# A change to a kernel

A Trainium2 kernel in Tile for eight cores. Each change is traced through the code before it is run; then its result is given, and at the end why.

## The inputs

From the reference program:

~~~python
D_MODEL = 1024
BATCH = 1
SEQ = 128
DEPTH = 2
DEC_BATCH = 1
DEC_SEQ = 128
PAST_LEN = 128
GRID_W = 64
N_EVEN = (DEPTH + 1) // 2
N_ODD = DEPTH // 2
N_HEADS_A = D_MODEL // 256
HEAD_DIM_A = 64
VAL_DIM_A = 2 * HEAD_DIM_A
MIX_A = N_HEADS_A * VAL_DIM_A
QK_W = N_HEADS_A * 2 * HEAD_DIM_A
SG_GROUPS = 4
SG_CHUNK = 128
SG_DIM = (D_MODEL - MIX_A) // SG_GROUPS
MIX_B = SG_GROUPS * SG_DIM
IN_W = 2 * QK_W + MIX_A + 2 * MIX_B
POOL_WINDOWS = (2, 4, 8, 16)
POOL_DIM = D_MODEL // len(POOL_WINDOWS)
N_EXPERTS = 16
N_EXPERT_GROUPS = 4
EXPERTS_PER_GROUP = N_EXPERTS // N_EXPERT_GROUPS
TOP_K = 2
D_FF_EXPERT = D_MODEL // 2
ROPE_BASE = 10000.0
Q_BLOCK = 128
N_MOD = 6
EPS = 1e-6
kernel_name = 'hybrid_diffusion_prefix_trunk_step'
~~~

## The kernel

This version passes the check below. Parts that the changes do not touch are left out, as marked.

~~~python
import math
import numpy as np
import concourse.bass as bass
import concourse.tile as tile
from concourse import mybir
from concourse.masks import make_identity
AF = mybir.ActivationFunctionType
OP = mybir.AluOpType
BF = mybir.dt.bfloat16
F32 = mybir.dt.float32
AX = mybir.AxisListType
G8 = [list(range(8))]
EPS = 1e-6
D = 1024
PACE = 3
LAM0 = 0.8 - 0.6 * math.exp(0.0)
NEG = -1.0e30
def input_shard_spec():
    ax = ("core_a", "core_b", "hbm")
    return {
        "w_gate": (None, ax, None, None),
        "w_up": (None, ax, None, None),
        "w_down": (None, ax, None, None),
    }
def _tables():
    half, nf = 32, 16
# ... lines 27 to 60 left out
def kernel(tc, ins, outs):
    nc = tc.nc
    ET = mybir.EngineType
    def bc(ap, dim, n):
        a = ap.unsqueeze(dim)
        s = list(a.shape)
        s[dim] = n
        return a.broadcast_to(s)
    def after(inst, on):
        tc.add_manual_dep(inst.ins, on.name, mybir.DependencyInfo(mybir.DependencyClass.Sync, mybir.DependencyReason.DATA), reason="pace")
        return inst
# ... lines 72 to 83 left out
    ):
        def bank(shape, dt=F32):
            return pb.tile(shape, dt, name="b", tag="b")
        def cank(shape, dt=F32):
            return pcp.tile(shape, dt, name="c", tag="c")
        class Block:
            def __init__(self, *aps):
                self.k = 0
                self.cm = tc.collective(replica_groups=G8, shared_outs=list(aps), sems=len(aps))
                self.cc = self.cm.__enter__()
            def xchg(self, out_ap, in_ap, repeat=None, rearrange=None):
                sem = self.cc.sems[self.k]
                self.k += 1
                kw = {"repeat": repeat} if repeat else {"rearrange": rearrange}
                inc = self.cc.remote_dma_broadcast_einops(out_ap, in_ap, remote_sem=sem, **kw)
                self.cc.wait_inc(sem, inc, acquire=[out_ap])
            def close(self):
                self.cm.__exit__(None, None, None)
        AG = dict(repeat="R p f -> S p R f")
# ... lines 103 to 108 left out
        mr0 = sp.tile([128, 8, 4], F32, name="mr0")
        mr1 = sp.tile([128, 8, 8], F32, name="mr1")
        rec1 = sp.tile([128, 2, 8, 64], F32, name="rec1", tag="rec1")
        B1_ = Block(mr0[:], mr1[:], rec1[:, 0], rec1[:, 1])
        cT = sp.tile([128, 2, 8], BF, name="cT")
# ... lines 114 to 116 left out
        idf = sp.tile([128, 128], F32, name="idf")
        make_identity(nc, idf[:])
        idb = sp.tile([128, 128], BF, name="idb")
        junk = sp.tile([128, 2], F32, name="junk")
        def mark_v():
            return nc.vector.memset(junk[:, 0:1], 0.0).ins
        def mark_a():
            return nc.scalar.activation(out=junk[:, 1:2], in_=epsT[:], func=AF.Copy).ins
        epsT = sp.tile([128, 1], F32, name="epsT")
        nc.vector.memset(epsT[:], EPS)
        mhalf = sp.tile([128, 2], F32, name="mhalf")
        nc.gpsimd.memset(mhalf[:], -0.5)
        def rstd(out, in_, n):
            nc.scalar.activation(out=out, in_=in_, func=AF.Ln, scale=1.0 / n, bias=epsT[0:out.shape[0], :])
            nc.scalar.activation(out=out, in_=out, func=AF.Exp, scale=-0.5)
        def T_ln():
            nc.scalar.preload_act_table_set("natural_log_exp_and_others")
        def T_silu():
            nc.scalar.preload_act_table_set("silu_and_others")
        pidS = nc.sync.partition_id()
        xs = sp.tile([128, 2, D], BF, name="xs", tag="hF")
        nc.sync.dma_start(out=xs[:, 0, :], in_=ins["x_prompt"][0], cond=pidS < 4)
        nc.sync.dma_start(out=xs[:, 1, :], in_=ins["x_sample"][0], cond=pidS >= 4)
        wa0 = wp.tile([128, 8, 256], BF, name="wa0", tag="w4")
# ... lines 141 to 143 left out
        brow = sp.tile([1, 12 * 128], BF, name="brow", tag="brow")
        bad = ins["b_ada"]
        nc.sync.dma_start(out=brow[:, 0:256], in_=bad[0:1, bass.ds(pidS * 256, 256)])
        win = wp.tile([128, 8, 5, 128], BF, name="win", tag="w12")
        win_v = ins["w_in"][0].rearrange("(kt p) (s h c) -> p kt s h c", p=128, s=5, h=4)
        def load_win(pos):
            s = (0, 1, 2, 4, 3)[pos]
            return nc.sync.dma_start(out=win[:, :, pos, :], in_=win_v[:, :, s, bass.ds(pidS % 4, 1), :].rearrange("p k h c -> p k (h c)"))
# ... lines 152 to 155 left out
        nrow = sp.tile([40, 128], BF, name="nrow")
        n1row = sp.tile([8, 128], BF, name="n1row")
        nc.gpsimd.dma_start(out=n1row[:], in_=ins["norm1_g"][0].rearrange("(a p) -> a p", p=128))
        rows = sp.tile([1, 512], BF, name="rows")
        nc.gpsimd.dma_start(out=rows[:, 0:64], in_=ins["q_norm_g"][0:1, :])
        nc.gpsimd.dma_start(out=rows[:, 64:128], in_=ins["k_norm_g"][0:1, :])
        pc = sp.tile([128, 129], F32, name="pc")
        nc.gpsimd.dma_start(out=pc[:], in_=pc_d[bass.ds(pidP, 1), :, :].rearrange("o p c -> p (o c)"))
        ck = sp.tile([128, 128], BF, name="ck")
        ck_v = ins["cache_k"][0, 0].rearrange("s h c d -> s h (c d)")
        nc.gpsimd.dma_start(out=ck[:], in_=ck_v[:, bass.ds(hdP, 1), :].rearrange("s h e -> s (h e)"))
        sgw = sp.tile([128, 128], BF, name="sgw")
        nc.gpsimd.dma_start(out=sgw[:], in_=ins["sg_w"][0][bass.ds(hdP, 1)].rearrange("g p q -> p (g q)"))
        sgb = sp.tile([1, 128], BF, name="sgb")
        nc.sync.dma_start(out=sgb[:], in_=ins["sg_b"][0][bass.ds(pidS % 4, 1), :])
        cv = sp.tile([128, 128], BF, name="cv")
        nc.sync.dma_start(out=cv[:], in_=ins["cache_v"][0, 0][:, bass.ds(pidS % 4, 1), :].rearrange("s h e -> s (h e)"))
        ones = sp.tile([128, 128], BF, name="ones")
        nc.vector.memset(ones[:], 1.0)
        nc.vector.tensor_copy(out=idb[:], in_=idf[:])
        neg = sp.tile([1, 256], BF, name="neg")
        onz = sp.tile([1, 4], BF, name="onz")
        nc.vector.memset(onz[:, 0:2], 1.0)
        nc.vector.memset(onz[:, 2:4], 0.0)
        onf = sp.tile([1, 128], F32, name="onf")
# ... lines 181 to 184 left out
        ce = sp.tile([128, 16], F32, name="ce")
# ... lines 186 to 189 left out
        sT = sp.tile([128, 2, 2, 8], BF, name="sT")
# ... lines 191 to 193 left out
        nc.vector.tensor_tensor(out=sTv[:, 1, :], in0=ce[:], in1=sTv[:, 0, :], op=OP.subtract)
        def mod_mm(w, ncols, boff, ps=None, cts=None):
            if ps is None:
                ps = cank([128, ncols, 2, 2])
            for ct in cts or range(ncols):
                o = ps[:, ct, :, :].rearrange("p l t -> p (l t)")
                for kt in range(8):
                    nc.tensor.matmul(o, lhsT=w[:, kt, ct * 128:ct * 128 + 128], rhs=sT[:, :, :, kt], start=kt == 0, stop=False)
                nc.tensor.matmul(o, lhsT=brow[0:1, boff + ct * 128:boff + ct * 128 + 128], rhs=onz[:], start=False, stop=True)
            return ps
        def mod_ev(dst, ps):
            nc.vector.reduce_sum(out=dst.rearrange("p (c t) -> p c t", t=2), in_=ps[:].rearrange("p c l t -> p c t l"), axis=AX.X)
        for i, nm in enumerate(("lam_q1", "lam_k1", "lam_q2", "lam_k2")):
# ... lines 207 to 209 left out
        def warm(n, rhs=None, dst=None):
            w = bank([128, 512]) if dst is None else dst
            for i in range(n):
                nc.tensor.matmul(w[:, 0:512], lhsT=ones[:], rhs=ones4 if rhs is None else rhs, start=True, stop=True)
# ... lines 214 to 217 left out
        xT = sp.tile([128, 8, 128], BF, name="xT", tag="xT")
        sqx = sp.tile([128, 8, 128], BF, name="sqx", tag="sqx")
# ... lines 220 to 226 left out
        mm0 = sp.tile([128, 4], F32, name="mm0")
# ... lines 228 to 233 left out
        rs1 = sp.tile([128, 128], F32, name="rs1")
# ... lines 235 to 240 left out
        xn = sp.tile([128, 8, 128], F32, name="xn", tag="xn")
        ng0 = sp.tile([128, 8], F32, name="ng0")
        nc.vector.tensor_copy(out=ng0[:], in_=psn0[:])
        xnP = sp.tile([128, 3, 128], F32, name="xnP", tag="t1")
        nc.gpsimd.tensor_tensor(out=xnP[:], in0=xT[:, 5:8], in1=bc(rs1[:], 1, 3), op=OP.mult)
        nc.vector.tensor_tensor(out=xn[:, 0:5], in0=xT[:, 0:5], in1=bc(rs1[:], 1, 5), op=OP.mult)
        gS = sp.tile([128, 512], F32, name="gS", tag="r2")
# ... lines 248 to 252 left out
        wa0b = wp.tile([128, 8, 512], BF, name="wa0b", tag="wd11")
# ... lines 254 to 260 left out
        def paced(inst, hold=None):
            if len(bulk) >= depth[0]:
                after(inst, bulk[-depth[0]].ins)
            if hold is not None:
                after(inst, hold)
            bulk.append(inst)
        def load_gu(l, e, k0=0, k1=8, hold=None):
            if (l, e) not in wgu:
                wgu[l, e] = wp.tile([128, 8, 2, 512], BF, name=f"wgu{l}{e}", tag=f"wgu{l}{e}")
            for k in range(k0, k1, 2):
                for j, nm in enumerate(("w_gate", "w_up")):
                    paced(nc.sync.dma_start(out=wgu[l, e][:, k:k + 2, j, :], in_=ins[nm][l, e].rearrange("(kt p) f -> p kt f", p=128)[:, k:k + 2, :]), hold if k == k0 and j == 0 else None)
        def load_d(l, e, hold=None):
            wd[l, e] = wp.tile([128, 4, D], BF, name=f"wd{l}{e}", tag=f"wd{l}{e}")
            for k in range(4):
                paced(nc.sync.dma_start(out=wd[l, e][:, k], in_=ins["w_down"][l, e][k * 128:k * 128 + 128, :]), hold if k == 0 else None)
        wa1 = pw = None
        def load_wa1(k0, k1, hold=None):
            nonlocal wa1
            if wa1 is None:
                wa1 = wp.tile([128, 8, 768], BF, name="wa1", tag="wgu11")
            for k in range(k0, k1, 2):
                paced(nc.sync.dma_start(out=wa1[:, k:k + 2, :], in_=wa_v[1][:, k:k + 2, bass.ds(pidS * 768, 768)]), hold if k == k0 else None)
        def load_pw(hold=None):
            nonlocal pw
            pw = wp.tile([128, 4, 2, 256], BF, name="pw", tag="w4")
            for g in range(0, 4, 2):
                paced(nc.sync.dma_start(out=pw[:, g:g + 2], in_=ins["pool_w"][0][g:g + 2].rearrange("g (k p) c -> p g k c", p=128)), hold if g == 0 else None)
        wout = wp.tile([128, 2, D], BF, name="wout", tag="w4")
        nc.sync.dma_start(out=wout[:], in_=ins["w_out"][0].rearrange("(a h p) n -> p a h n", a=2, h=4)[:, :, bass.ds(pidS % 4, 1), :].rearrange("p a h n -> p a (h n)"))
        xr_ = sp.tile([32, D], BF, name="xr_", tag="xr_")
# ... lines 292 to 294 left out
        rwb = sp.tile([128, 8, 16], BF, name="rwb")
        nc.sync.dma_start(out=rwb[:], in_=ins["router_w"].rearrange("(a p) e -> p a e", p=128))
        rbb = sp.tile([32, 16], BF, name="rbb")
        nc.sync.dma_start(out=rbb[:], in_=ins["router_b"][:].unsqueeze(0).broadcast_to([32, 16]))
        sel = sp.tile([16, 2], F32, name="sel")
        pm = sp.tile([128, 3, 128], F32, name="pm")
# ... lines 301 to 304 left out
        ms0 = sp.tile([128, 16], F32, name="ms0")
        nc.vector.tensor_copy(out=ms0[:].unsqueeze(2), in_=mr0[:].rearrange("p r (c t) -> p (r c) t", t=2)[:, :, bass.ds(tr, 1)])
        A1 = sp.tile([128, 8], F32, name="A1")
        nc.vector.scalar_tensor_tensor(out=A1[:], in0=ms0[:, 8:16], scalar=1.0, in1=ng0[:], op0=OP.add, op1=OP.mult)
        hT = sp.tile([128, 8, 128], BF, name="hT", tag="hT")
        hL = sp.tile([128, 8, 128], BF, name="hL", tag="hL")
        hF = sp.tile([128, 8, 128], F32, name="hF", tag="hF")
# ... lines 312 to 315 left out
        def xn_(dt):
            return xn[:, dt, :] if dt < 5 else xnP[:, dt - 5, :]
        def hf_(dt):
            nc.vector.tensor_scalar(out=hF[:, dt, :], in0=xn_(dt), scalar1=A1[:, dt:dt + 1], scalar2=ms0[:, dt:dt + 1], op0=OP.mult, op1=OP.add)
        def ht_(k):
            nc.scalar.activation(out=hT[:, 2 * k:2 * k + 2, :], in_=hF[:, 2 * k:2 * k + 2, :], func=AF.Copy)
        def hl_(k, eng):
            eng.tensor_tensor(out=hL[:, 2 * k:2 * k + 2, :], in0=hF[:, 2 * k:2 * k + 2, :], in1=hT[:, 2 * k:2 * k + 2, :], op=OP.subtract)
# ... lines 324 to 331 left out
        TC = sp.tile([128, 2, 2, 64], F32, name="TC", tag="TC")
        TS = sp.tile([128, 2, 2, 64], F32, name="TS", tag="TS")
        KG = sp.tile([128, 64], F32, name="KG")
# ... lines 335 to 344 left out
        lp = sp.tile([128, 2, 64], F32, name="lp")
        nc.gpsimd.tensor_tensor(out=lp[:], in0=lvv[:, 0::2, :], in1=lvv[:, 1::2, :], op=OP.mult)
        sbg = sp.tile([128, 128], F32, name="sbg")
# ... lines 348 to 357 left out
        sq = sp.tile([128, 256], F32, name="sq", tag="sq")
        sst = sp.tile([128, 4], F32, name="sst")
        rqk = sp.tile([128, 4], F32, name="rqk")
        kn = sp.tile([128, 128], F32, name="kn")
        t1 = sp.tile([128, 256], F32, name="t1", tag="t1")
        t2 = sp.tile([128, 256], F32, name="t2", tag="t2")
        rot = sp.tile([128, 256], F32, name="rot", tag="rot")
# ... lines 365 to 377 left out
        mm1 = sp.tile([128, 8], F32, name="mm1")
# ... lines 379 to 381 left out
        gvg = sp.tile([128, 128], F32, name="gvg")
        nc.scalar.activation(out=gvg[:], in_=psv[:, 128:256], func=AF.Gelu_apprx_tanh)
        gug = sp.tile([128, 128], F32, name="gug")
        nc.scalar.activation(out=gug[:], in_=psg[:], func=AF.Gelu_apprx_tanh)
        pys = [py.tile([128, 512], F32, name=f"y{c}", tag=f"y{c}") for c in range(2)]
# ... lines 387 to 392 left out
        qT = sp.tile([128, 128], F32, name="qT")
        kT = sp.tile([128, 256], F32, name="kT")
        sgwT = sp.tile([128, 128], F32, name="sgwT")
        sgbf = sp.tile([1, 128], F32, name="sgbf")
        cvf = sp.tile([128, 128], F32, name="cvf")
        ls = sp.tile([128, 2], F32, name="ls")
        vf = sp.tile([128, 128], F32, name="vf")
# ... lines 400 to 412 left out
        nc.tensor.matmul(psm[:], lhsT=gvg[:], rhs=sgwT[:], start=True, stop=False)
        nc.tensor.matmul(psm[:], lhsT=onf[:], rhs=sgbf[:], start=False, stop=True)
        nb = sp.tile([128, 2], F32, name="nb")
        for c in range(2):
            nc.vector.tensor_reduce(out=nb[:, c:c + 1], in_=pys[c][:, 0:256], op=OP.min, axis=AX.X)
        pex = sp.tile([128, 2, 256], F32, name="pex", tag="pex")
        sm = sp.tile([128, 2], F32, name="sm")
        for c in range(2):
            nc.scalar.activation(out=pex[:, c, :], in_=pys[c][:, 0:256], func=AF.Exp, scale=-1.0, bias=nb[:, c:c + 1], accum_out=sm[:, c:c + 1])
        le = sp.tile([128, 2], F32, name="le")
        nc.scalar.activation(out=le[:], in_=ls[:], func=AF.Exp)
        nlam = sp.tile([128, 1], F32, name="nlam")
        aTt = [sp.tile([128, 2, 128], F32, name=f"aTt{c}") for c in range(2)]
        pm1 = mod_mm(wa0b, 4, 256, cts=(0,))
        psp = [bank([128, 2, 128]), cank([128, 2, 128])]
        psw = [bank([128, 4, 128]) for _ in range(2)]
        for c in range(2):
            for f in range(2):
                nc.tensor.transpose(psp[c][:, f, :], pex[:, c, 128 * f:128 * f + 128], idf[:])
        sgo = sp.tile([128, 128], F32, name="sgo")
        nc.vector.tensor_tensor(out=sgo[:], in0=gug[:], in1=psm[:], op=OP.mult)
        cat = sp.tile([128, 2, 2, 128], BF, name="cat", tag="cat")
        nc.vector.tensor_copy(out=cat[:, 1, 0], in_=sgo[:])
        nc.vector.tensor_copy(out=aTt[0][:], in_=psp[0][:])
        nc.vector.tensor_tensor(out=cat[:, 1, 1], in0=sgo[:], in1=cat[:, 1, 0], op=OP.subtract)
        nc.scalar.activation(out=aTt[1][:], in_=psp[1][:], func=AF.Copy)
        nc.vector.scalar_tensor_tensor(out=nlam[:], in0=le[:, 1:2], scalar=-LAM0, in1=le[:, 0:1], op0=OP.add, op1=OP.subtract)
        rc = sp.tile([128, 2], F32, name="rc")
        nc.vector.reciprocal(out=rc[:], in_=sm[:])
        r1 = sp.tile([128, 1], F32, name="r1")
        nc.vector.tensor_tensor(out=r1[:], in0=rc[:, 1:2], in1=nlam[:], op=OP.mult)
        def gate_part(h):
            for j in range(4):
                dt = 4 * h + j
                for l in range(2):
                    nc.tensor.matmul(psw[h][:, j, :], lhsT=wout[:, 1, dt * 128:dt * 128 + 128], rhs=cat[:, 1, l, :], start=(j == 0 and l == 0), stop=False, skip_group_check=True)
        pov = cank([128, 2, 128])
        for c in range(2):
            nc.tensor.matmul(pov[:, c, :], lhsT=aTt[c][:, 0, :], rhs=cvf[:], start=True, stop=False)
            nc.tensor.matmul(pov[:, c, :], lhsT=aTt[c][:, 1, :], rhs=vf[:], start=False, stop=True)
        gate_part(0)
        gate_part(1)
        mod_mm(wa0b, 4, 256, pm1, (1, 2, 3))
        t0_ = sp.tile([128, 128], F32, name="t0_", tag="ta")
        nc.vector.tensor_scalar(out=t0_[:], in0=pov[:, 0, :], scalar1=rc[:, 0:1], scalar2=None, op0=OP.mult)
        pso = sp.tile([128, 128], F32, name="pso", tag="at")
        nc.vector.scalar_tensor_tensor(out=pso[:], in0=pov[:, 1, :], scalar=r1[:], in1=t0_[:], op0=OP.mult, op1=OP.add)
        sqo = sp.tile([128, 128], F32, name="sqo", tag="sqo")
        sso = sp.tile([128, 1], F32, name="sso")
        nc.scalar.activation(out=sqo[:], in_=pso[:], func=AF.Square, accum_out=sso[:])
        selb = sp.tile([16, 2], BF, name="selb")
        nc.vector.tensor_copy(out=selb[:], in_=sel[:])
        rso = sp.tile([128, 1], F32, name="rso")
        rstd(rso[:], sso[:], 128)
        ao = sp.tile([128, 128], F32, name="ao")
        nc.vector.scalar_tensor_tensor(out=ao[:], in0=pso[:], scalar=rso[:], in1=sbg[:], op0=OP.mult, op1=OP.mult)
        mod_ev(mm1[:], pm1)
        B1_.xchg(mr1[:], mm1[:], **AG)
        rb2 = sp.tile([32, 16], F32, name="rb2")
        nc.vector.tensor_scalar(out=rb2[:], in0=rbb[:], scalar1=2.0, scalar2=None, op0=OP.mult)
        rwf = sp.tile([128, 8, 16], F32, name="rwf")
        nc.vector.tensor_copy(out=rwf[:], in_=rwb[:])
        pso2 = cank([128, 128], F32)
        nc.tensor.transpose(pso2[:], ao[:], idf[:])
        nc.scalar.activation(out=cat[:, 0, 0], in_=pso2[:], func=AF.Copy)
        nc.vector.tensor_tensor(out=cat[:, 0, 1], in0=pso2[:], in1=cat[:, 0, 0], op=OP.subtract)
        for h in range(2):
            for l in range(2):
                for j in range(4):
                    dt = 4 * h + j
                    nc.tensor.matmul(psw[h][:, j, :], lhsT=wout[:, 0, dt * 128:dt * 128 + 128], rhs=cat[:, 0, l, :], start=False, stop=l == 1, skip_group_check=True)
            src1 = sp.tile([128, 128, 4], F32, name=f"src1{h}", tag=f"src1{h}")
            if h == 0:
                nc.vector.tensor_copy(out=src1[:].rearrange("p n d -> p d n"), in_=psw[h][:])
            else:
                g_e1 = nc.scalar.activation(out=src1[:].rearrange("p n d -> p d n"), in_=psw[h][:], func=AF.Copy)
            B1_.xchg(rec1[:, h], src1[:].rearrange("p (s i) d -> p s (i d)", s=8), rearrange="R p S f -> S p R f")
        B1_.close()
        load_gu(0, 0, 2, 8, g_e1.ins)
        yb0 = []
        for t in range(2):
            yb = sp.tile([128, 144, 8], BF, name=f"yb0{t}", tag=("xT", "sqx")[t])
            nc.gpsimd.memset(yb[:, 0:8, :], 0.0)
            nc.gpsimd.memset(yb[:, 136:144, :], 0.0)
            yb0.append(yb)
        x1all = wp.tile([128, 10, 2, 128], BF, name="x1all", tag="wd11")
        nc.gpsimd.memset(x1all[:, 0:1], 0.0)
        nc.gpsimd.memset(x1all[:, 9:10], 0.0)
        psx0 = cank([128, 8, 32], BF)
        for dt in range(8):
            nc.tensor.transpose(psx0[:, dt, :], xr_[:, dt * 128:dt * 128 + 128], idb[0:32, 0:32])
        xown = sp.tile([128, 32, 8], F32, name="xown", tag="xown")
        nc.vector.tensor_copy(out=xown[:].rearrange("p n d -> p d n"), in_=psx0[:])
        ms1 = sp.tile([128, 2, 32], F32, name="ms1")
        nc.vector.tensor_copy(out=ms1[:], in_=mr1[:].rearrange("p r (c t) -> p t (r c)", t=2))
        psn = cank([128, 40], BF)
        nc.tensor.transpose(psn[:], nrow[:], idb[0:40, 0:40])
        ng = sp.tile([128, 40], F32, name="ng")
        nc.vector.tensor_copy(out=ng[:], in_=psn[:])
        A2 = [None, None]
        A2[0] = sp.tile([128, 2, 8], F32, name="A2_0")
        nc.vector.scalar_tensor_tensor(out=A2[0][:], in0=ms1[:, :, 16:24], scalar=1.0, in1=bc(ng[:, 16:24], 1, 2), op0=OP.add, op1=OP.mult)
        mm2 = sp.tile([128, 12], F32, name="mm2")
        pm2 = mod_mm(wa1, 6, 768)
        warm(2)
        mr2 = sp.tile([128, 8, 12], F32, name="mr2")
        ha0 = sp.tile([128, 2, 8, 128], BF, name="ha0", tag="xn")
        gTa0 = sp.tile([16, 8, 32], BF, name="gTa0")
        big = wp.tile([128, 48, 128], BF, name="big", tag="w12")
        kvr = big[:, 0:16].rearrange("p (r a) b -> p r (a b)", r=8)
        ha1 = sp.tile([128, 2, 8, 128], BF, name="ha1", tag="hF")
        gTa1 = [sp.tile([16, 8, 16], BF, name=f"gTa1{t}") for t in range(2)]
        rec3 = [sp.tile([128, 8, 256], BF, name="rec3")[:], big[:, 16:32].rearrange("p (r a) b -> p r (a b)", r=8)]
        rec5 = [sp.tile([128, 8, 128], BF, name=f"rec5{t}", tag=("hT", "hL")[t]) for t in range(2)]
        xall = [big[:, 32:40], big[:, 40:48]]
        PARTS = ((4, 0, 2), (2, 1, 4), (2, 3, 4))
        rec5v = rec5[1][:].rearrange("p r f -> p (r f)")
        rec5b = [rec5v[:, a * 128:a * 128 + n * 128].rearrange("p (r f) -> p r f", r=8) for a, (n, q, st) in zip((0, 4, 6), PARTS)]
        xallb = [sp.tile([16 * n, 8, 128], BF, name=f"xallb{q}")[:] for n, q, st in PARTS]
        B2_ = Block(ha0[:, 0], ha0[:, 1], mr2[:], gTa0[:], x1all[:, 1:9], rec3[0], ha1[:, 0], rec3[1], gTa1[0][:], ha1[:, 1], rec5[0][:], gTa1[1][:], kvr, xall[0], *rec5b, *xallb)
        class Route:
            def __init__(self, l, k, T, A2v, shv, ha, gTa, blk):
                self.N, self.T, self.nm, self.A2v, self.shv = 16 * T, T, f"{l}{k}", A2v, shv
                self.ha, self.gTa, self.blk = ha, gTa, blk
                nm = self.nm
                self.s2 = sp.tile([128, T, 16, 8], BF, name="s2_" + nm, tag="s2_")
                self.xa = sp.tile([128, T, 16, 8], F32, name="xa_" + nm, tag="TC")
                self.rs = sp.tile([128, T, 16], F32, name="rs_" + nm, tag="rs_")
                self.hb = sp.tile([128, T, 8, 16], BF, name="hb_" + nm, tag="hb_")
                self.hf = sp.tile([128, 8, T, 16], F32, name="hf_" + nm, tag="TS")
            def sq(self, t, xr):
                self.sa(t, xr)
                self.sv(t, xr)
            def sa(self, t, xr):
                if self.T > 1:
                    nc.scalar.activation(out=self.s2[:, t], in_=xr, func=AF.Square)
                else:
                    nc.vector.tensor_tensor(out=self.s2[:, t], in0=xr, in1=xr, op=OP.mult)
            def sv(self, t, xr):
                nc.vector.tensor_tensor(out=self.xa[:, t], in0=xr, in1=bc(self.A2v[:, t], 1, 16), op=OP.mult)
            def norm(self, t):
                p2 = cank([128, 16])
                for dt in range(8):
                    nc.tensor.matmul(p2[:], lhsT=ones[:], rhs=self.s2[:, t, :, dt], start=dt == 0, stop=dt == 7)
                rstd(self.rs[:, t], p2[:], D)
            def send(self, t):
                nc.vector.tensor_tensor(out=self.xa[:, t], in0=self.xa[:, t], in1=bc(self.rs[:, t], 2, 8), op=OP.mult)
                self.hi = nc.vector.tensor_tensor(out=self.hb[:, t].rearrange("p d n -> p n d"), in0=self.xa[:, t], in1=bc(self.shv[:, t], 1, 16), op=OP.add)
                self.blk.xchg(self.ha[t], self.hb[:, t].rearrange("p d n -> p (d n)"), **AG)
            def full(self):
                nc.vector.tensor_tensor(out=self.hf[:].rearrange("p d t i -> p t i d"), in0=self.xa[:], in1=bc(self.shv, 2, 16), op=OP.add)
            def logits(self):
                pr = cank([self.N, 16])
                for dt in range(8):
                    nc.tensor.matmul(pr[:], lhsT=self.hf[:, dt].rearrange("p t i -> p (t i)"), rhs=rwf[:, dt, :], start=dt == 0, stop=dt == 7)
                self.sc = sp.tile([self.N, 16], F32, name="sc_" + self.nm, tag="sc_")
                nc.scalar.activation(out=self.sc[:], in_=pr[:], func=AF.Tanh, scale=0.5)
            def topk(self):
                N, nm = self.N, self.nm
                sc_ = self.sc
                tt = nc.vector.tensor_tensor
                se = sp.tile([N, 16], F32, name="se_" + nm, tag="se_")
                nc.vector.scalar_tensor_tensor(out=se[:], in0=sc_[:], scalar=1.0, in1=rb2[0:N, :], op0=OP.add, op1=OP.add)
                mxp = sp.tile([N, 4, 2], F32, name="mxp_" + nm, tag="mxp_")
                mnp = sp.tile([N, 4, 2], F32, name="mnp_" + nm, tag="mnp_")
                sev = se[:].rearrange("p (g a b) -> p g a b", g=4, a=2)
                tt(out=mxp[:], in0=sev[:, :, :, 0], in1=sev[:, :, :, 1], op=OP.max)
                tt(out=mnp[:], in0=sev[:, :, :, 0], in1=sev[:, :, :, 1], op=OP.min)
                g4 = sp.tile([N, 4, 4], F32, name="g4_" + nm, tag="g4_")
                tt(out=g4[:, 0, :], in0=mxp[:, :, 0], in1=mxp[:, :, 1], op=OP.max)
                tt(out=g4[:, 1, :], in0=mxp[:, :, 0], in1=mxp[:, :, 1], op=OP.min)
                tt(out=g4[:, 2, :], in0=mnp[:, :, 0], in1=mnp[:, :, 1], op=OP.max)
                tt(out=g4[:, 1, :], in0=g4[:, 1, :], in1=g4[:, 2, :], op=OP.max)
                tt(out=g4[:, 3, :], in0=g4[:, 0, :], in1=g4[:, 1, :], op=OP.add)
                gm = sp.tile([N, 1], F32, name="gm_" + nm, tag="gm_")
                nc.vector.reduce_max(out=gm[:], in_=g4[:, 3, :], axis=AX.X)
                m16 = sp.tile([N, 4, 4], F32, name="m16_" + nm, tag="m16_")
                tt(out=m16[:], in0=se[:].rearrange("p (g a) -> p g a", g=4), in1=bc(g4[:, 1, :], 2, 4), op=OP.is_ge)
                nc.vector.scalar_tensor_tensor(out=m16[:], in0=sc_[:].rearrange("p (g a) -> p g a", g=4), scalar=1.0, in1=m16[:], op0=OP.add, op1=OP.mult)
                nc.vector.scalar_tensor_tensor(out=m16[:], in0=bc(g4[:, 3, :], 2, 4), scalar=gm[:], in1=m16[:], op0=OP.is_ge, op1=OP.mult)
                ws = sp.tile([N, 1], F32, name="ws_" + nm, tag="ws_")
                nc.vector.reduce_sum(out=ws[:], in_=m16[:].rearrange("p g a -> p (g a)"), axis=AX.X)
                nc.vector.reciprocal(out=ws[:], in_=ws[:])
                gt = self.gt = sp.tile([N, 16], BF, name="gt_" + nm, tag="gt_")
                nc.vector.tensor_scalar(out=gt[:], in0=m16[:].rearrange("p g a -> p (g a)"), scalar1=ws[:], scalar2=None, op0=OP.mult)
            def gates(self):
                N, T, nm = self.N, self.T, self.nm
                pg = cank([16, N], BF)
                nc.tensor.transpose(pg[:], self.gt[:], idb[0:N, 0:N])
                gTs = sp.tile([16, N], BF, name="gTs_" + nm, tag="gTs_")
                nc.vector.tensor_copy(out=gTs[:], in_=pg[:])
                self.blk.xchg(self.gTa, gTs[:], **AG)
                self.gm = mark_v()
            def gcol(self, t=0):
                if t == 0:
                    self.dg = sp.tile([128, self.T, 2, 128], BF, name="dg_" + self.nm, tag="cat" if self.nm == "0x" else "dg_" + self.nm)
                pg = cank([128, 2, 128])
                for e in range(2):
                    nc.tensor.matmul(pg[:, e, :], lhsT=selb[:, e:e + 1].broadcast_to([16, 128]), rhs=self.gTa[:, :, 16 * t:16 * t + 16], start=True, stop=True)
                nc.scalar.activation(out=self.dg[:, t], in_=pg[:], func=AF.Copy)
        class Half:
            def __init__(self, l, route, tcol, g2, yb, nm):
                self.l, self.rt, self.tc_, self.g2, self.yb, self.nm = l, route, tcol, g2, yb, nm
                self.ps = [None] * 4
                self.sg = [None] * 4
                self.a = [None] * 4
                self.aT = sp.tile([128, 2, 4, 128], BF, name="aT" + nm, tag={"a": "r2", "b": "xr_"}[nm[1]])
            def mm(self, g, k0=0, k1=8):
                e, fp = divmod(g, 2)
                if k0 == 0:
                    self.ps[g] = bank([128, 2, 256])
                ps = self.ps[g]
                for kt in range(k0, k1):
                    for j in range(2):
                        for f in range(2):
                            c = 256 * fp + 128 * f
                            nc.tensor.matmul(ps[:, j, 128 * f:128 * f + 128], lhsT=wgu[self.l, e][:, kt, j, c:c + 128], rhs=self.rt.ha[self.tc_].rearrange("p r (d n) -> p r d n", d=8)[:, :, kt, :], start=(kt == 0 and j == 0 and f == 0), stop=kt == 7, skip_group_check=True)
            def eva(self, g):
                sg = self.sg[g] = rp.tile([128, 256], F32, name="sg")
                nc.scalar.activation(out=sg[:], in_=self.ps[g][:, 0, :], func=AF.Silu)
            def evv(self, g):
                a = self.a[g] = ap_.tile([128, 256], BF, name="a")
                nc.vector.tensor_tensor(out=a[:], in0=self.ps[g][:, 1, :], in1=self.sg[g][:], op=OP.mult)
            def ev(self, g):
                self.eva(g)
                self.evv(g)
            def tr(self, g, eng="v"):
                e, fp = divmod(g, 2)
                nc.vector.tensor_tensor(out=self.aT[:, e, 2 * fp:2 * fp + 2, :], in0=self.a[g][:].rearrange("p (f t) -> p f t", f=2), in1=bc(self.rt.dg[:, self.tc_, e, :], 1, 2), op=OP.mult)
            def dn(self, g, bs=(0, 1), js=None):
                e, fp = divmod(g, 2)
                if g == 0 and bs[0] == 0:
                    self.yps = [py.tile([128, 4, 128], F32, name=f"y{b}", tag=f"y{b}") for b in range(2)]
                for b in bs:
                    for f in range(2):
                        ft = 2 * fp + f
                        for j in js or range(4):
                            dt = 4 * b + j
                            nc.tensor.matmul(self.yps[b][:, j, :], lhsT=wd[self.l, e][:, ft, dt * 128:dt * 128 + 128], rhs=self.aT[:, e, ft, :], start=(g == 0 and f == 0 and j == 0), stop=(g == 3 and f == 1), skip_group_check=True)
            def tail(self):
                self.dn(3, (0,))
                self.dv(0)
                self.dn(3, (1,))
                self.dv(1)
            def dv(self, b):
                self.dvi = nc.vector.tensor_tensor(out=self.yb[:, :, 4 * b:4 * b + 4].rearrange("p n d -> p d n"), in0=self.yps[b][:], in1=bc(self.g2[:, 4 * b:4 * b + 4], 2, 128), op=OP.mult)
            def part(self, k):
                n, q, st = PARTS[k]
                ps = py.tile([128, n, 128], F32, name=f"y{k}", tag=f"y{k}") if k < 2 else bank([128, n, 128])
                for g in range(4):
                    e, fp = divmod(g, 2)
                    for f in range(2):
                        ft = 2 * fp + f
                        for j in range(n):
                            dt = q + st * j
                            nc.tensor.matmul(ps[:, j, :], lhsT=wd[self.l, e][:, ft, dt * 128:dt * 128 + 128], rhs=self.aT[:, e, ft, :], start=(g == 0 and f == 0 and j == 0), stop=(g == 3 and f == 1), skip_group_check=True)
                    if k == 0 and g == 1:
                        self.tr(3)
                nc.vector.tensor_tensor(out=self.yb[k].rearrange("p n d -> p d n"), in0=ps[:], in1=bc(self.g2[:, q::st], 2, 128), op=OP.mult)
        class Chain:
            def __init__(self, t):
                self.t, self.nm = t, f"c{t}"
            def recv(self):
                t = self.t
                self.rec3 = rec3[t]
                ybv = yb0[t][:]
                win_ap = bass.AP(ybv.tensor, ybv.offset, [ybv.ap[0], [128, 8], [1, 256]])
                B2_.xchg(self.rec3, win_ap, rearrange="R p S n -> S p R n")
            def pre(self):
                self.pT = [cank([128, 128]) for _ in range(2)]
                for h in range(2):
                    for l in range(2):
                        nc.tensor.matmul(self.pT[h][:], lhsT=x1w[:, l, self.t, 16 * h:16 * h + 16, :].rearrange("p n d -> p (n d)"), rhs=idb[:], start=l == 0, stop=False)
            def c1(self):
                t, nm = self.t, self.nm
                ss = self.ss = sp.tile([128, 2], F32, name="ss" + nm, tag="ss")
                xT_ = self.xT = sp.tile([128, 2, 128], F32, name="xT" + nm, tag="rot")
                jk = sp.tile([128, 128], F32, name="jk" + nm, tag="sq")
                for h in range(2):
                    for r in range(8):
                        nc.tensor.matmul(self.pT[h][:], lhsT=self.rec3[:, r, 128 * h:128 * h + 128], rhs=idb[:], start=False, stop=r == 7)
                    nc.scalar.activation(out=jk[:], in_=self.pT[h][:], func=AF.Square, accum_out=ss[:, h:h + 1])
                    nc.vector.tensor_copy(out=xT_[:, h], in_=self.pT[h][:])
            def norm(self):
                t, nm = self.t, self.nm
                pw2 = cank([128, 2])
                nc.tensor.matmul(pw2[:], lhsT=pm[:, 2], rhs=self.ss[:], start=True, stop=True)
                rw = self.rw = sp.tile([128, 2], F32, name="rw" + nm, tag="rw")
                nc.vector.tensor_scalar(out=rw[:], in0=pw2[:], scalar1=EPS, scalar2=None, op0=OP.add)
                nc.gpsimd.tensor_tensor(out=rw[:], in0=rw[:], in1=mhalf[:], op=OP.pow)
            def scaled(self):
                t, nm, rw = self.t, self.nm, self.rw
                pr_ = self.pr = sp.tile([128, 2, 128], F32, name="pr" + nm, tag="t1")
                nc.vector.tensor_scalar(out=pr_[:, 0], in0=pm[:, 0], scalar1=rw[:, 0:1], scalar2=None, op0=OP.mult)
                nc.scalar.activation(out=pr_[:, 1], in_=pm[:, 1], func=AF.Copy, scale=rw[:, 1:2])
            def own(self):
                t, nm = self.t, self.nm
                w4 = sp.tile([128, 4, 128], F32, name="w4" + nm, tag="w4_")
                w2 = sp.tile([128, 2, 128], F32, name="w2" + nm, tag="w2_")
                xo = self.xo = sp.tile([128, 16, 8], F32, name="xo" + nm, tag="t2")
                xov = xo[:].rearrange("p n d -> p (n d)")
                tt = nc.gpsimd.tensor_tensor
                tt(out=w4[:], in0=self.rec3[:, 0:4, 64:192], in1=self.rec3[:, 4:8, 64:192], op=OP.add)
                tt(out=w2[:], in0=w4[:, 0:2], in1=w4[:, 2:4], op=OP.add)
                tt(out=xov, in0=w2[:, 0], in1=w2[:, 1], op=OP.add)
                tt(out=xo[:], in0=xo[:], in1=x1[:, t], op=OP.add)
            def c2(self):
                t, nm = self.t, self.nm
                pd = cank([128, 16, 8])
                for h in range(2):
                    nc.tensor.matmul(pd[:].rearrange("p n d -> p (n d)"), lhsT=self.xT[:, h], rhs=self.pr[:, h], start=h == 0, stop=h == 1)
                dm = sp.tile([128, 16, 8], F32, name="dm" + nm, tag="dm")
                nc.vector.tensor_tensor(out=dm[:], in0=pd[:], in1=bc(A1b[:, t], 1, 16), op=OP.mult)
                db = self.db = sp.tile([128, 8, 2, 16], BF, name="db" + nm, tag="db")
                dbh = db[:, :, 0, :].rearrange("p d n -> p n d")
                nc.vector.tensor_copy(out=dbh, in_=dm[:])
                nc.vector.tensor_tensor(out=db[:, :, 1, :].rearrange("p d n -> p n d"), in0=dm[:], in1=dbh, op=OP.subtract)
            def pool(self):
                psl = self.psl = cank([128, 2, 8, 16])
                for g in range(4):
                    for j in range(2):
                        for k in range(2):
                            nc.tensor.matmul(psl[:, :, 2 * g + j, :], lhsT=pw[:, g, k, 128 * j:128 * j + 128], rhs=self.db[:, 2 * g + k, :, :], start=k == 0, stop=k == 1)
            def c3a(self):
                t, nm = self.t, self.nm
                tm = self.tm = sp.tile([128, 16, 8], F32, name="tm" + nm, tag="tm")
                nc.vector.reduce_sum(out=tm[:], in_=self.psl[:].rearrange("p l d n -> p n d l"), axis=AX.X)
                nc.vector.tensor_tensor(out=tm[:], in0=tm[:], in1=bc(gps[:, t], 1, 16), op=OP.mult)
            def c3(self):
                t, nm, tm = self.t, self.nm, self.tm
                xr2 = self.xr2 = sp.tile([128, 16, 8], F32, name="xr2" + nm)
                nc.vector.tensor_tensor(out=xr2[:], in0=tm[:], in1=self.xo[:], op=OP.add)
                self.rt = Route(1, nm, 1, A2[1][:, t:t + 1, :], ms2[:, t:t + 1, 24:32], [ha1[:, t]], gTa1[t][:], B2_)
                self.rt.sq(0, xr2[:])
                return self.rt
        class FinalParts:
            def __init__(self, t, ch, half):
                self.t, self.ch, self.half = t, ch, half
                self.xh, self.psx, self.got = [], [None] * 3, [None] * 3
                for n, q, st in PARTS:
                    xh = sp.tile([128, 2, 16, n], BF, name=f"xh{q}", tag=f"xh{q}")
                    nc.gpsimd.tensor_copy(out=xh[:, 0], in_=ch.xr2[:, :, q::st])
                    nc.gpsimd.tensor_tensor(out=xh[:, 1], in0=ch.xr2[:, :, q::st], in1=xh[:, 0], op=OP.subtract)
                    self.xh.append(xh[:].rearrange("p l n d -> p l (n d)"))
            def send(self, k):
                B2_.xchg(rec5b[k], self.half.yb[k].rearrange("p (s n) d -> p s (n d)", s=8), rearrange="R p S n -> S p R n")
            def out(self, k):
                psx = self.psx[k] = cank([16 * PARTS[k][0], 128])
                for l in range(2):
                    nc.tensor.matmul(psx[:], lhsT=self.xh[k][:, l], rhs=idb[:], start=l == 0, stop=False)
                for r in range(8):
                    i = nc.tensor.matmul(psx[:], lhsT=rec5b[k][:, r, :], rhs=idb[:], start=False, stop=r == 7)
                    if r == 0:
                        self.got[k] = i.ins
            def last(self, k, on=None):
                n, q, st = PARTS[k]
                xo = sp.tile([16 * n, 128], BF, name=f"xo{self.t}{k}", tag=f"xo{k}")
                i = nc.vector.tensor_copy(out=xo[:], in_=self.psx[k][:])
                if on is not None:
                    after(i, on)
                B2_.xchg(xallb[k], xo[:], **AG)
                nc.sync.dma_start(out=outs[self.t][0].rearrange("(r i) (d q c) -> q (i d) r c", i=16, d=n, q=st)[q], in_=xallb[k])
        class Final:
            def __init__(self, t, ch, half):
                self.t, self.ch, self.half = t, ch, half
                xh = self.xh = sp.tile([128, 2, 16, 8], BF, name=f"xh_{t}", tag="sqo")
                nc.gpsimd.tensor_copy(out=xh[:, 0], in_=ch.xr2[:])
                nc.gpsimd.tensor_tensor(out=xh[:, 1], in0=ch.xr2[:], in1=xh[:, 0], op=OP.subtract)
            def send(self):
                self.rec5 = rec5[self.t]
                B2_.xchg(self.rec5[:], self.half.yb[:].rearrange("p (s n) d -> p s (n d)", s=8), rearrange="R p S n -> S p R n")
            def out(self):
                t = self.t
                psx = cank([128, 128])
                for l in range(2):
                    nc.tensor.matmul(psx[:], lhsT=self.xh[:, l].rearrange("p n d -> p (n d)"), rhs=idb[:], start=l == 0, stop=False)
                for r in range(8):
                    nc.tensor.matmul(psx[:], lhsT=self.rec5[:, r, :], rhs=idb[:], start=False, stop=r == 7)
                xo = sp.tile([128, 128], BF, name=f"xo{t}", tag="xo")
                nc.vector.tensor_copy(out=xo[:], in_=psx[:])
                B2_.xchg(xall[t], xo[:], **AG)
                nc.sync.dma_start(out=outs[t][0].rearrange("(r i) (d c) -> (i d) r c", i=16, d=8), in_=xall[t])
        R0 = Route(0, "x", 2, A2[0][:], ms1[:, :, 8:16], [ha0[:, 0], ha0[:, 1]], gTa0[:], B2_)
        r2 = sp.tile([128, 2, 2, 2, 64], F32, name="r2", tag="r2")
        r3 = sp.tile([128, 2, 2, 16, 4], F32, name="r3", tag="r3")
        x1 = sp.tile([128, 2, 16, 8], F32, name="x1")
        def fold(t, h, eng):
            rv = rec1[:, h].rearrange("p (t h) f -> p t h f", h=4)
            r3v = r3[:, t, h].rearrange("p i d -> p (i d)")
            eng.tensor_tensor(out=r2[:, t, h], in0=rv[:, t, 0:2], in1=rv[:, t, 2:4], op=OP.add)
            eng.tensor_tensor(out=r3v, in0=r2[:, t, h, 0], in1=r2[:, t, h, 1], op=OP.add)
            eng.tensor_tensor(out=r3[:, t, h], in0=r3[:, t, h], in1=bc(ms1[:, t, 4 * h:4 * h + 4], 1, 16), op=OP.mult)
            eng.tensor_tensor(out=x1[:, t, :, 4 * h:4 * h + 4], in0=r3[:, t, h], in1=xown[:, 16 * t:16 * t + 16, 4 * h:4 * h + 4], op=OP.add)
        fold(1, 0, nc.gpsimd)
        for h in range(2):
# ... lines 808 to 811 left out
        fold(1, 1, nc.vector)
        R0.send(0)
        R0.sq(1, x1[:, 1])
        load_gu(0, 1, 0, 2, R0.hi.ins)
# ... lines 816 to 822 left out
        x1b = sp.tile([128, 2, 128], BF, name="x1b")
        x1w = sp.tile([128, 2, 2, 32, 8], BF, name="x1w")
        nc.gpsimd.memset(x1w[:, 1], 0.0)
        R0.send(1)
        R0.full()
        mod_ev(mm2[:], pm2)
        B2_.xchg(mr2[:], mm2[:], **AG)
        kvs = sp.tile([128, 2, 128], BF, name="kvs")
        nc.vector.tensor_tensor(out=kvs[:, 0, :].rearrange("p (c d) -> p c d", c=2), in0=kn[:].rearrange("p (c d) -> p c d", c=2), in1=bc(KG[:], 1, 2), op=OP.mult)
        nc.vector.tensor_copy(out=kvs[:, 1, :], in_=vf[:])
        A = Half(0, R0, 0, ms1[:, 0, 24:32], yb0[0][:, 8:136, :], "0a")
        B = Half(0, R0, 1, ms1[:, 1, 24:32], yb0[1][:, 8:136, :], "0b")
# ... lines 835 to 846 left out
        ms2 = sp.tile([128, 2, 48], F32, name="ms2")
        nc.gpsimd.tensor_copy(out=ms2[:], in_=mr2[:].rearrange("p r (c t) -> p t (r c)", t=2))
        A1b = sp.tile([128, 2, 8], F32, name="A1b")
        A2[1] = sp.tile([128, 2, 8], F32, name="A2_1")
        for o, a, b in ((A1b, 8, 8), (A2[1], 32, 24)):
            nc.gpsimd.tensor_scalar(out=o[:], in0=ms2[:, :, a:a + 8], scalar1=1.0, scalar2=None, op0=OP.add)
            nc.gpsimd.tensor_tensor(out=o[:], in0=o[:], in1=bc(ng[:, b:b + 8], 1, 2), op=OP.mult)
        gps = sp.tile([128, 2, 8], F32, name="gps")
        nc.gpsimd.tensor_tensor(out=gps[:], in0=ms2[:, :, 16:24], in1=bc(ng[:, 32:40], 1, 2), op=OP.mult)
        B.mm(0, 4, 8)
        B.eva(0)
# ... lines 858 to 870 left out
        x1bv = x1b[:].rearrange("p t (n d) -> p t n d", d=8)
        B2_.xchg(x1all[:, 1:9].rearrange("p r t f -> p r (t f)"), x1b[:].rearrange("p t f -> p (t f)"), **AG)
        nc.scalar.activation(out=x1w[:, 0, :, 8:24, :], in_=x1[:], func=AF.Copy)
        nc.gpsimd.tensor_tensor(out=x1w[:, 1, :, 8:24, :], in0=x1[:], in1=x1bv, op=OP.subtract)
        A.dn(0)
        A.evv(3)
# ... lines 877 to 880 left out
        CA, CB = Chain(0), Chain(1)
# ... lines 882 to 886 left out
        B.eva(1)
        nc.vector.tensor_copy(out=x1w[:, 0, :, 0:8, :].rearrange("p t n d -> p t (n d)"), in_=x1all[:, bass.ds(pid, 1), :, 64:128].rearrange("p o t f -> p (o t) f"))
        nc.vector.tensor_copy(out=x1w[:, 0, :, 24:32, :].rearrange("p t n d -> p t (n d)"), in_=x1all[:, bass.ds(pid + 2, 1), :, 0:64].rearrange("p o t f -> p (o t) f"))
        CA.pre()
        B.mm(2, 0, 3)
# ... lines 892 to 911 left out
        RA = CA.rt
# ... lines 913 to 918 left out
        T_silu()
        RA.send(0)
        RA.full()
        B.dn(2)
# ... lines 923 to 928 left out
        yb1 = [sp.tile([128, 128, 8], BF, name="yb10", tag="pex")[:], [sp.tile([128, 128, n], BF, name=f"yb11{q}")[:] for n, q, st in PARTS]]
# ... lines 930 to 948 left out
        FA = Final(0, CA, H1A)
# ... lines 950 to 960 left out
        RB = CB.rt
# ... lines 962 to 969 left out
        T_silu()
        RB.send(0)
        RB.full()
        H1A.dn(2)
        RB.logits()
        RB.topk()
        H1A.tail()
        FA.send()
        H1B = Half(1, RB, 0, ms2[:, 1, 40:48], yb1[1], "1b")
        H1B.mm(0, 0, 6)
        RB.gates()
        H1B.mm(0, 6, 8)
        H1B.ev(0)
        B2_.xchg(kvr, kvs[:].rearrange("p a b -> p (a b)"), **AG)
        nc.sync.dma_start(out=outs[2][0, 0].rearrange("s h c d -> s h (c d)"), in_=kvr[:, 0:4, 0:128])
        nc.sync.dma_start(out=outs[3][0, 0], in_=kvr[:, 0:4, 128:256])
        H1B.mm(1)
        FA.out()
        H1B.ev(1)
        H1B.mm(2, 0, 4)
        RB.gcol()
        FB = FinalParts(1, CB, H1B)
        H1B.mm(2, 4, 8)
        H1B.eva(2)
        H1B.tr(0)
        H1B.tr(1)
        H1B.evv(2)
        H1B.tr(2)
        H1B.mm(3)
        H1B.ev(3)
        H1B.part(0)
        FB.send(0)
        H1B.part(1)
        FB.send(1)
        H1B.part(2)
        FB.send(2)
        FB.out(0)
        FB.last(0)
        FB.out(1)
        FB.last(1)
        FB.out(2)
        FB.last(2)
        B2_.close()
        ms_pool.__exit__(None, None, None)
        ms_front.__exit__(None, None, None)
        ms_all.__exit__(None, None, None)
~~~

## The check

Each version is built for the chip and then run in the instruction-level simulator with its race detector on. The run must end, and the outputs must be finite and agree with the reference within bounds. A version can fail by a data race, a semaphore race, a deadlock, NaN or inf, wrong values, a read of memory that it has not written, or a refusal by the build. The simulator fills memory that was never written with NaN and refuses most reads of bytes that still belong to an earlier tile. Tile gives a tile its slot at its first write; tiles of one tag take their slots in the order in which the code first writes them, while other ready work may be reordered; a deadlock over slots is found when the kernel is built.

## Change 1, to the kernel above

~~~diff
--- before.py
+++ after.py
@@ -525,11 +525,13 @@
         rec3 = [sp.tile([128, 8, 256], BF, name="rec3")[:], big[:, 16:32].rearrange("p (r a) b -> p r (a b)", r=8)]
         rec5 = [sp.tile([128, 8, 128], BF, name=f"rec5{t}", tag=("hT", "hL")[t]) for t in range(2)]
         xall = [big[:, 32:40], big[:, 40:48]]
-        PARTS = ((4, 0, 2), (2, 1, 4), (2, 3, 4))
+        PARTS = ((4, 0, 2), (2, 1, 4), (1, 3, 1), (1, 7, 1))
         rec5v = rec5[1][:].rearrange("p r f -> p (r f)")
-        rec5b = [rec5v[:, a * 128:a * 128 + n * 128].rearrange("p (r f) -> p r f", r=8) for a, (n, q, st) in zip((0, 4, 6), PARTS)]
-        xallb = [sp.tile([16 * n, 8, 128], BF, name=f"xallb{q}")[:] for n, q, st in PARTS]
-        B2_ = Block(ha0[:, 0], ha0[:, 1], mr2[:], gTa0[:], x1all[:, 1:9], rec3[0], ha1[:, 0], rec3[1], gTa1[0][:], ha1[:, 1], rec5[0][:], gTa1[1][:], kvr, xall[0], *rec5b, *xallb)
+        rec5b = [rec5v[:, a * 128:a * 128 + n * 128].rearrange("p (r f) -> p r f", r=8) for a, (n, q, st) in zip((0, 4), PARTS)]
+        recd = [sp.tile([128, 8, 128], BF, name=f"recd{i}") for i in range(2)]
+        resd = sp.tile([128, 8, 4, 16], BF, name="resd")
+        xallb = [sp.tile([16 * n, 8, 128], BF, name=f"xallb{q}")[:] for n, q, st in PARTS[:2]]
+        B2_ = Block(ha0[:, 0], ha0[:, 1], mr2[:], gTa0[:], x1all[:, 1:9], rec3[0], ha1[:, 0], rec3[1], gTa1[0][:], ha1[:, 1], rec5[0][:], gTa1[1][:], kvr, xall[0], *rec5b, *xallb, recd[0][:], recd[1][:], resd[:].rearrange("p r a n -> p r (a n)"))
         class Route:
             def __init__(self, l, k, T, A2v, shv, ha, gTa, blk):
                 self.N, self.T, self.nm, self.A2v, self.shv = 16 * T, T, f"{l}{k}", A2v, shv
@@ -668,7 +670,7 @@
                             nc.tensor.matmul(ps[:, j, :], lhsT=wd[self.l, e][:, ft, dt * 128:dt * 128 + 128], rhs=self.aT[:, e, ft, :], start=(g == 0 and f == 0 and j == 0), stop=(g == 3 and f == 1), skip_group_check=True)
                     if k == 0 and g == 1:
                         self.tr(3)
-                nc.vector.tensor_tensor(out=self.yb[k].rearrange("p n d -> p d n"), in0=ps[:], in1=bc(self.g2[:, q::st], 2, 128), op=OP.mult)
+                nc.vector.tensor_tensor(out=self.yb[k].rearrange("p n d -> p d n"), in0=ps[:], in1=bc(self.g2[:, q:q + st * (n - 1) + 1:st], 2, 128), op=OP.mult)
         class Chain:
             def __init__(self, t):
                 self.t, self.nm = t, f"c{t}"
@@ -748,13 +750,21 @@
         class FinalParts:
             def __init__(self, t, ch, half):
                 self.t, self.ch, self.half = t, ch, half
-                self.xh, self.psx, self.got = [], [None] * 3, [None] * 3
-                for n, q, st in PARTS:
+                self.xh, self.psx, self.got = [], [None] * 4, [None] * 4
+                xs = self.xs = sp.tile([128, 2, 2, 16], BF, name="xs")
+                xd = ch.xr2[:, :, 3::4].rearrange("p n d -> p d n")
+                nc.gpsimd.tensor_copy(out=xs[:, 0], in_=xd)
+                nc.gpsimd.tensor_tensor(out=xs[:, 1], in0=xd, in1=xs[:, 0], op=OP.subtract)
+                B2_.xchg(resd[:].rearrange("p r a n -> p r (a n)"), xs[:].rearrange("p l d n -> p (l d n)"), **AG)
+                for n, q, st in PARTS[:2]:
                     xh = sp.tile([128, 2, 16, n], BF, name=f"xh{q}", tag=f"xh{q}")
                     nc.gpsimd.tensor_copy(out=xh[:, 0], in_=ch.xr2[:, :, q::st])
                     nc.gpsimd.tensor_tensor(out=xh[:, 1], in0=ch.xr2[:, :, q::st], in1=xh[:, 0], op=OP.subtract)
                     self.xh.append(xh[:].rearrange("p l n d -> p l (n d)"))
             def send(self, k):
+                if k > 1:
+                    B2_.xchg(recd[k - 2][:], self.half.yb[k].rearrange("p n d -> p (n d)"), **AG)
+                    return
                 B2_.xchg(rec5b[k], self.half.yb[k].rearrange("p (s n) d -> p s (n d)", s=8), rearrange="R p S n -> S p R n")
             def out(self, k):
                 psx = self.psx[k] = cank([16 * PARTS[k][0], 128])
@@ -764,6 +774,16 @@
                     i = nc.tensor.matmul(psx[:], lhsT=rec5b[k][:, r, :], rhs=idb[:], start=False, stop=r == 7)
                     if r == 0:
                         self.got[k] = i.ins
+            def direct(self, k):
+                i, q = k - 2, PARTS[k][1]
+                psx = cank([128, 128])
+                for l in range(2):
+                    nc.tensor.matmul(psx[:], lhsT=resd[:, :, 2 * l + i, :], rhs=idb[:], start=l == 0, stop=False)
+                for r in range(8):
+                    nc.tensor.matmul(psx[:], lhsT=recd[i][:, r, :], rhs=idb[:], start=False, stop=r == 7)
+                xo = sp.tile([128, 128], BF, name=f"xd{k}")
+                nc.vector.tensor_copy(out=xo[:], in_=psx[:])
+                nc.sync.dma_start(out=outs[self.t][0, :, 128 * q:128 * q + 128], in_=xo[:])
             def last(self, k, on=None):
                 n, q, st = PARTS[k]
                 xo = sp.tile([16 * n, 128], BF, name=f"xo{self.t}{k}", tag=f"xo{k}")
@@ -1003,12 +1023,14 @@
         FB.send(1)
         H1B.part(2)
         FB.send(2)
+        H1B.part(3)
+        FB.send(3)
         FB.out(0)
         FB.last(0)
         FB.out(1)
         FB.last(1)
-        FB.out(2)
-        FB.last(2)
+        FB.direct(2)
+        FB.direct(3)
         B2_.close()
         ms_pool.__exit__(None, None, None)
         ms_front.__exit__(None, None, None)
~~~

### Trace

1. Hunks in order.
- `PARTS` goes from three to four entries: `(4,0,2)`, `(2,1,4)`, `(1,3,1)`, `(1,7,1)`. `rec5b` and `xallb` shrink to two. New tiles are `recd[0..1]` [128,8,128] BF and `resd` [128,8,4,16] BF, and the `B2_` list changes.
- `part`: the slice of `g2` gets an explicit end.
- `FinalParts.__init__`: new tile `xs`, two gpsimd ops and one exchange into `resd`. `xh` is built only for two parts.
- `send`: an all-gather for k > 1. New method `direct`: a `cank` bank, ten matmuls, a copy to `xd{k}` and an output DMA.
- The tail adds `part(3)` and `send(3)`, and replaces `out(2)`/`last(2)` by `direct(2)`/`direct(3)`.

2. Semaphores. `sems=len(aps)`, and `xchg` takes `self.cc.sems[self.k]` and increments `k`. The list holds 14 fixed entries through `xall[0]`, then 2 + 2 + 2 + 1 = 7, so 21. The calls are: `R0.send` twice, `R0.gates`, `mr2`, `x1all`, two `recv`, `RA.send`, `RA.gates`, `RB.send`, `FA.send`, `RB.gates`, `kvr` and `FA.out`, which make 14 (some lie in omitted lines, unchanged). Then come `resd`, four sends and two `last`, which make 7. Total 21, with indices 0 to 20. Before it was 14 + 3 + 3 = 20. No index runs past the end and no semaphore is used twice.

3. Does the list order have to equal the call order? `resd` is last in the list but is exchanged 15th. `xchg` picks the semaphore by call count and names the destination by `out_ap`, so nothing printed ties list position to semaphore. Every core runs the same order, so sender and receiver agree on the index. The builder's treatment of `shared_outs` is not printed; each new destination is in it, covering its whole tile.

4. Receiving memory of `rec5[1]`. `rec5b[0]` is columns 0:512, viewed [128,8,64]; `rec5b[1]` is 512:768, viewed [128,8,32]. Columns 768:1024 are no longer written. Does anything read them? `out(0)` reads 64 columns per r and `out(1)` reads 32. `direct` reads only `recd` and `resd`. No reader remains.

5. `part` by hand. k=0: `0:7:2` gives 0,2,4,6. k=1: `1:6:4` gives 1,5. k=2: `3:4:1` gives 3. k=3: `7:8:1` gives 7. After `bc(...,2,128)` the shape is [128,n,128], equal to `ps`. The old `q::st` with (1,3,1) would have given five entries, so the edit is needed. For k=2 and k=3, `yb[k]` is [128,128,1]: `yb1` comprehends over `PARTS`, so it now has four tiles, `yb112` being absent and `yb113`, `yb117` present. `dt = q + st*j` with j=0 is 3 and 7. The accumulation starts at g=0, f=0, j=0 and stops at g=3, f=1, all in one bank. `tr(3)` still runs only in k=0, before its g=3 matmuls.

6. PSUM slots. `part(2)` and `part(3)` each take a `bank`, evacuated by the vector multiply. The last earlier banks belong to `mm(2)` and `mm(3)`, whose readers `eva`, `evv` and `ev` precede. The pool counts are omitted. No new bank is held while another is awaited: each part is written and read before the next needs a slot.

7. Residual. `xr2` is [128,16,8], token n, block d. `[:, :, 3::4]` selects d = 3 and 7, rearranged to [128,2,16], matching `xs[:, 0]`. High goes to `xs[:,0]`, and the remainder to `xs[:,1]`. Gpsimd touches only SBUF here, which is legal; the Trainium skill's GPSIMD page forbids only PSUM and warns about reads across cores, while these elementwise ops stay in their partitions. The source "p (l d n)" is 64 wide and the destination [128,8,64] fits `R p f -> S p R f`. Index a = 2*l + d, so `2 * l + i` picks level l and block 3 or 7.

8. Name `xs`. An older tile has name `xs` with tag `hF`. Could the new one take that slot while `ha1` lives there? The new tile passes no tag. Untagged tiles such as `xallb{q}`, all alive at once, are separated by name, so its tag is not `hF`. Repeated names occur already (`b`, `c`, `sg`), and the Python variable is local.

9. `direct` by hand. k=2: i=0, q=3. For r, `recd[0][:, r, :]` is core r's partial [128 features, 128 tokens]. Each `Half` computes its own experts for all 128 tokens, so the sum over r=0..7 is the whole expert output, transposed by `idb` into [tokens, features]. Tokens in `yb` follow `ha` order, r*16+n. `resd[:, :, 2l+i, :]` is [128,8,16], columns r*16+n, the same order. Matmul flags: start at l=0, stop at r=7, ten matmuls in one bank, 512 B wide. k=3: i=1, q=7, the same.

10. Is a two-level `lhsT` legal? The pattern is step 64 count 8, step 1 count 16: 128 columns, partitions in dim 0. The skill's SBUF page says later dims are plain element steps along a partition, with a 4-D tensor layout, so the encoding has room. `rhs` with three dims is printed in `mm`; a three-dim `lhsT` is not. The Trainium skill states no rule refusing it for the stationary operand, which leaves some builder risk, not a finding.

11. Output. `outs[t][0, :, 384:512]` and `896:1024`, rows being tokens 0..127. `last(0)` covers blocks 0,2,4,6; `last(1)`, with q=4 and index 1, covers 1,5. The eight blocks are covered once, with no overlapping writes. Tile orders the DMA behind the copy into `xo`, and `xd2`, `xd3` are separate slots.

12. Order of arrival. `direct` reads `recd[i]` after `wait_inc(sem, inc, acquire=[out_ap])` in `send`, and `resd` after the same in the constructor. Both sit in fresh slots without an earlier tile, so a remote write cannot meet older data. No wait is left from the removed `out(2)`/`last(2)`; their exchange goes with them, counted in step 2. `got` is only a list now of length 4.

13. Space. Added bytes per partition: `recd` 4096, `resd` 1024, `xs` 128, `xd2`+`xd3` 512, so 5760. Removed: `xallb3` 2048, `xh3` 128, `xo2` 256, so 2432. The two `yb11` tiles of 256 replace one of 512. Net 3328. Known weights: four `wgu` 65536, four `wd` 32768, `w4` 4096, `w12` 12288, total 114688. Before the change the printed `sp` tags come to roughly 93000. Together, with the net 3328, that is near 211000 against about 212,800 usable, before `rp`, `ap_` and hidden tiles. The pool counts and hidden tiles are omitted, so the total cannot be formed exactly; this is a real but undecided risk of a refusal.

14. Weighing. Semaphore count, shapes, token order, coverage and first writes all close. What stays open is space (step 13) and, less, the stationary pattern (step 10); both would be refusals by the build. The riskiest new access is the strided read of `resd`, closed for data by `acquire=[out_ap]` in `xchg`. The forecast is a pass, with a build refusal for space as the main alternative.

Verdict before the run: it passes the check (chance of passing: 63 in 100).

### Result

The version was refused by the build.

~~~text
AssertionError: matmul: the stationary operand (lhsT) lowers to [[512, 128], [64, 8], [1, 16]], which must be a [K, M] pattern with exactly one free dimension (got 3 dims including the partition dim); slice or rearrange lhsT so its free dims merge (the compiler back end: "RHS AP can only have one free dimension")
~~~

## Trying a fix

The build refuses the stationary operand of the first loop in `direct`. `resd` is [128, 8, 4, 16], so a partition row is 512 elements and `resd[:, :, 2 * l + i, :]` is [[512, 128], [64, 8], [1, 16]]: eight runs of 16, spaced 64 apart. A step of 64 cannot merge with a run of 16, so two free dimensions remain where `lhsT` may have one. Step 10 described this pattern but judged it encodable. The change's new `direct` set it off. The other stationary slices there, `recd[i][:, r, :]`, are contiguous. A repair must place the 128 token columns of one level side by side. A local copy after arrival does so and leaves the exchange, with its R-major destination, alone. `t1` and `rot` last hold `pr` and `xT` of `CB`, read in `c2`.

~~~diff
--- before.py
+++ after.py
@@ -777,7 +777,9 @@
             def direct(self, k):
                 i, q = k - 2, PARTS[k][1]
+                rt = sp.tile([128, 2, 8, 16], BF, name=f"rt{k}", tag=("t1", "rot")[i])
+                nc.vector.tensor_copy(out=rt[:], in_=resd[:, :, i::2, :].rearrange("p r l n -> p l r n"))
                 psx = cank([128, 128])
                 for l in range(2):
-                    nc.tensor.matmul(psx[:], lhsT=resd[:, :, 2 * l + i, :], rhs=idb[:], start=l == 0, stop=False)
+                    nc.tensor.matmul(psx[:], lhsT=rt[:, l].rearrange("p r n -> p (r n)"), rhs=idb[:], start=l == 0, stop=False)
                 for r in range(8):
                     nc.tensor.matmul(psx[:], lhsT=recd[i][:, r, :], rhs=idb[:], start=False, stop=r == 7)
~~~

`rt[:, l]` has steps 16 and 1 over 8 and 16, which merge to 128 unit-step columns in the order r*16+n. `i::2` picks a = i and i + 2, the high and low level of block 3 or 7. Each copy needs 512 bytes in a slot that already holds 1024, so space does not grow. The remaining risk is the change's own net 3328 bytes, which the first refusal may have hidden, and left-out users of the two tags. Chance of passing: 72 in 100.

The patched version was refused by the build.

~~~text
ValueError: Not enough space for pool "rp" with 2 kb per partition, max_allocated=0 in MemoryType.SB. There was 1.59375 kb per partition left
Pool allocated at kernel.py:79
~~~

### A second try, on top of the first

The first fault is gone: no operand is refused, and space, left open in step 13, now shows. Pool `rp` asks for 2 kb per partition and 1.59375 kb, 1632 bytes, was left. Its shortfall is 416 bytes, but `ap_` likely follows, so the whole net growth of 3328 bytes should be recovered. It comes from `recd` 4096, `resd` 1024, `xs` 128 and `xd` 512, less the removed 2432. `xall[1]`, `big[:, 40:48]`, is exactly [128, 8, 128] and no longer has a printed user, so `recd[0]` fits there and saves 2048. The four `yb11` tiles take 2048 and the `xd` tiles 512; all are first written after `CB` has finished with `w2_`, `dm`, `tm`, `db`, `w4_` and `sq`. Those slots can hold them.

~~~diff
--- before.py
+++ after.py
@@ -529,5 +529,5 @@
         rec5v = rec5[1][:].rearrange("p r f -> p (r f)")
         rec5b = [rec5v[:, a * 128:a * 128 + n * 128].rearrange("p (r f) -> p r f", r=8) for a, (n, q, st) in zip((0, 4), PARTS)]
-        recd = [sp.tile([128, 8, 128], BF, name=f"recd{i}") for i in range(2)]
+        recd = [xall[1], sp.tile([128, 8, 128], BF, name="recd1")]
         resd = sp.tile([128, 8, 4, 16], BF, name="resd")
         xallb = [sp.tile([16 * n, 8, 128], BF, name=f"xallb{q}")[:] for n, q, st in PARTS[:2]]
@@ -784,5 +784,5 @@
                 for r in range(8):
                     nc.tensor.matmul(psx[:], lhsT=recd[i][:, r, :], rhs=idb[:], start=False, stop=r == 7)
-                xo = sp.tile([128, 128], BF, name=f"xd{k}")
+                xo = sp.tile([128, 128], BF, name=f"xd{k}", tag=("w4_", "sq")[i])
                 nc.vector.tensor_copy(out=xo[:], in_=psx[:])
                 nc.sync.dma_start(out=outs[self.t][0, :, 128 * q:128 * q + 128], in_=xo[:])
@@ -949,5 +949,5 @@
         load_d(1, 1)
         RA.topk()
-        yb1 = [sp.tile([128, 128, 8], BF, name="yb10", tag="pex")[:], [sp.tile([128, 128, n], BF, name=f"yb11{q}")[:] for n, q, st in PARTS]]
+        yb1 = [sp.tile([128, 128, 8], BF, name="yb10", tag="pex")[:], [sp.tile([128, 128, n], BF, name=f"yb11{q}", tag=tg)[:] for (n, q, st), tg in zip(PARTS, ("w2_", "dm", "tm", "db"))]]
         H1A = Half(1, RA, 0, ms2[:, 0, 40:48], yb1[0], "1a")
         H1A.mm(0)
~~~

The edits free 2048 + 2048 + 512 = 4608 bytes, more than the 3328 added, and no slot grows: the new tenants need 1024, 512, 256, 256, 256 and 256 bytes. The last users in those slots belong to `CB` and precede `RB.send`, so nothing they need waits on the new tiles. Remaining risks are a left-out user of these tags or of `xall[1]`, and faults that only the simulator can show. Chance of passing: 77 in 100.

The patched version passed the check.

The run confirms that the single-axis stationary view and the freed bytes together get past both refusals and pass the check; the patched version was not run on a chip. It cures both faults and keeps the direct output, at the price of one vector copy per block between arrival and the matmuls. Laying `resd` out with its axis of 4 ahead of `r` is another place to mend, untried.

The three space edits were run together, so none is proven needed alone. That `ap_` follows `rp`, and that no left-out line uses the borrowed tags, were guesses. The slot `t1` is not 1024 bytes: `xnP` makes it 1536. "no longer has a printed user" is wrong of `xall[1]`: it had none before the change either. "A repair must place the 128 token columns of one level side by side" is too strict: one constant step between the columns also leaves a single free dimension, as with `resd` and its source laid out so that the axis of 4 comes last, which was not tried.

## Why change 1 failed

The first message states its own rule: a stationary operand has exactly one free dimension, so its free axes must merge, which axes of more than one element, as here, do only when the outer step equals the inner step times the inner count. The kernel before the change kept to it. Its multi-axis stationary views are contiguous and merge, as `self.hf[:, dt].rearrange("p t i -> p (t i)")` in `logits` and the `x1w` slice in `pre`; split views appear there as `rhs`.

The second refusal follows another rule. Every pool must find its full size in what the pools allocated earlier leave of a partition, and untagged tiles such as those of the change each add to that sum. The kernel before the change fitted; its tags let later tiles stand in the slots of finished ones, and the change brought its new buffers in without any. The two faults are independent: making the operand legal did not shrink anything, and the first refusal hid the second.

On a chip. The build refuses this version, so no program exists and nothing reaches a chip.

The trace in hindsight. Step 10 went wrong. It formed the right pattern, then took the general 4-D tensor layout as covering the stationary operand: "so the encoding has room". It noted that a three-dim `rhs` is printed and a three-dim `lhsT` is not, yet left that as "some builder risk". The printed code gave the cue: `logits`, `pre` and `Final.out` flatten contiguous axes of `lhsT` with a rearrange, while `mm` gives `rhs` a split view. The Trainium skill's TensorE page, in its constraints for fast weight load, speaks of one step between weight columns, which fits a single free dimension.

Step 13 was closer than the verdict. Its net growth is right, and it named the pools still to come, but it left a margin of about 1,800 bytes undecided. Step 14 ranked this risk above the operand and still forecast a pass. The runs show that both were real. The idle `xall[1]` and the finished `CB` tags were printed, so the growth could have been offset when the change was written.

To carry over. When a new matmul slices a middle axis of a gathered tile for `lhsT`, lower the view to step and count pairs and check that the free dims merge into one. A multi-dimensional `rhs` elsewhere does not show that the stationary operand may have the same form. When new untagged tiles use up most of the estimated margin, offset their bytes with idle memory or finished tags before forecasting a fit.
